# A change to a kernel

A Trainium2 kernel in raw Bass. Each change is traced through the code before it is run; then its result is given, and at the end why.

## The inputs

From the reference program:

~~~python
D_MODEL = 1024
BATCH = 1
SEQ = 256
DEPTH = 1
N_MEM = 256
D_MIX = D_MODEL
DN_HEADS = 4
DN_HEAD_DIM = 128
DN_WIDTH = DN_HEADS * DN_HEAD_DIM
CONV_WIDTH = 4
CHUNK = 64
S5_WIDTH = D_MIX - DN_WIDTH
S5_CH_PER_GROUP = 16
S5_GROUPS = S5_WIDTH // S5_CH_PER_GROUP
S5_STATE = 64
X_HEADS = 4
X_HEAD_DIM = D_MODEL // X_HEADS
D_FF = -(-8 * D_MODEL // (3 * 256)) * 256
EPS = 1e-6
OFF_Q = 0
OFF_K = OFF_Q + DN_WIDTH
OFF_V = OFF_K + DN_WIDTH
OFF_Z = OFF_V + DN_WIDTH
OFF_A = OFF_Z + DN_WIDTH
OFF_B = OFF_A + DN_HEADS
OFF_U = OFF_B + DN_HEADS
D_IN = OFF_U + S5_WIDTH
DEPTH_2 = 2
HEAD_DIM = 64
N_HEADS = D_MODEL // HEAD_DIM
N_SB_HEADS = N_HEADS // 2
N_MOBA_HEADS = N_HEADS - N_SB_HEADS
N_FOX_HEADS = N_HEADS
Q_BLOCK = 128
MOBA_BLOCK = 256
MOBA_TOPK = 3
ROPE_THETA = 10000.0
MEM_LEN = 256
XA_HEADS = 4
XA_HEAD_DIM = 64
XA_DIM = XA_HEADS * XA_HEAD_DIM
D_FF_2 = 2816
CONV_WIDTH_2 = 3
RMS_EPS = 1e-6
NEG_INF = -1e9
N_EVEN = (DEPTH_2 + 1) // 2
N_ODD = DEPTH_2 // 2
def setup_inputs(seed=0):
    out = dict(first_inputs(seed))
    for name, value in second_inputs(seed + 1).items():
        if name != "x":
            out[name + "_2"] = value
    return out
def setup_inputs(seed=0):
    import zlib
    import numpy as np
    out = dict(_drawn_inputs(seed))
    spreads = {}
    factors = {'norm_mix_g': 3.097,
     'dn_norm_g': 4.849,
     's5_a_re': 8.0,
     's5_a_im': 3.014,
     's5_b_re': 4.348,
     's5_b_im': 4.272,
     's5_c_re': 4.276,
     's5_c_im': 4.274,
     's5_log_dt': 3.15,
     's5_b_glu': 8.0,
     'norm_x_g': 8.0,
     'norm_mem_g': 8.0,
     'norm_ffn_g': 3.123,
     'norm_mix_g_2': 3.486,
     'norm_xa_g_2': 8.0,
     'norm_mem_g_2': 8.0,
     'norm_ffn_g_2': 2.951,
     'ffn_conv_b_2': 2.914,
     'final_norm_g_2': 2.791}
    for name, (base, spread) in spreads.items():
        noise = np.random.default_rng([zlib.crc32(name.encode()), seed]).standard_normal(out[name].shape)
        drawn = base * np.exp(spread * noise) if base else spread * noise
        out[name] = __import__('jax').numpy.asarray(drawn.astype(out[name].dtype))
    for name, factor in factors.items():
        out[name] = (out[name] * factor).astype(out[name].dtype)
    return out
~~~

## The kernel

This version passes the check below. Parts that the changes do not touch are left out, as marked.

~~~python
from contextlib import ExitStack
import numpy as np
import concourse.bass as bass
from concourse import mybir
P = 128
T = 256
D = 1024
KD = D // P
TT = T // P
F32, F32R, BF16, I32 = mybir.dt.float32, mybir.dt.float32r, mybir.dt.bfloat16, mybir.dt.int32
ACT = mybir.ActivationFunctionType
ALU = mybir.AluOpType
AX = mybir.AxisListType
EPS = 1e-6
NF = 22
# ... lines 16 to 29 left out
FIRST, _n = {}, 0
for _name, _kind, _k, _m in LINEARS:
    FIRST[_name] = _n
# ... lines 33 to 49 left out
MEM2B_AT = {6 + m: m for m in range(KD)}
# ... lines 51 to 109 left out
    def inc(self, label, *events, by=1):
        sem = self.sem(label)
        self.counts[label] += by
        for e in events:
            assert e not in self.events, e
            self.events[e] = (label, self.counts[label])
        return sem, by
    def at(self, event):
        if self.known is None:
            return self.sem("first_pass"), 1
        label, value = self.known[event]
        return self.sem(label), value
# ... lines 122 to 130 left out
def build(nc, io, known):
    with ExitStack() as ctx:
        sig = Signals(nc, ctx, known)
        inc, at, last = sig.inc, sig.at, sig.last
        def sb(name, shape, dt=F32):
            return ctx.enter_context(nc.sbuf_tensor(name, shape, dt))
        RAW = sb("w_raw", [P, RAW_SLOTS, 1024])
        WHI = sb("w_hi", [P, SPLIT_SLOTS, 1024], F32R)
        WLO = sb("w_lo", [P, SPLIT_SLOTS, 1024], F32R)
        H = sb("h", [P, KD, T])
        AH, AL = sb("a_hi", [P, KD, T], F32R), sb("a_lo", [P, KD, T], F32R)
        BH, BL = sb("b_hi", [P, KD, T], F32R), sb("b_lo", [P, KD, T], F32R)
        K1, V1 = sb("k1", [P, KD, T]), sb("v1", [P, TT, D])
        KM, VM = sb("k_mem2", [P, 2, 2, T]), sb("v_mem2", [P, 2, TT, T])
        PARS, CONS = sb("pars", [P, PAR_COLS]), sb("cons", [P, CON_COLS])
        BFC = sb("bf_consts", [P, 2, P], BF16)
        FOX_SEL = sb("fox_selector", [P, 16], BF16)
# ... lines 148 to 154 stand in the diff
        PS = ctx.enter_context(nc.psum_tensor("banks", [P, 8, 512], F32))
        bank = [PS[:, i, :] for i in range(8)]
# ... lines 157 to 165 left out
        def par(name, i=0, rows=slice(0, P), n=1):
            return PARS[rows, PAR[name] + i:PAR[name] + i + n]
# ... lines 168 to 172 left out
        def sel(h, lo, n, w=P):
# ... lines 174 to 180 left out
        A = (AH, AL)
        B = (BH, BL)
# ... lines 183 to 194 left out
        MEM1, MEM2 = area(12800, KD, T), area(14848, KD, T)
# ... lines 196 to 212 left out
        FS = area(9728, 6, T)
# ... lines 214 to 224 left out
        def _(sp):
            sp.dma_start(PARS[:], io["pars"]).then_inc(*inc("pars_landed", "pars", by=16))
            sp.dma_start(H[:], io["x"]).then_inc(*inc("x_landed", "x", by=16))
            for s in range(SLOTS):
# ... lines 229 to 235 left out
                if s == 5:
                    sp.dma_start(MEM1, io["mem1"]).then_inc(*inc("mem1_landed", "mem1", by=16))
                    sp.dma_start(MEM2, io["mem2"]).then_inc(*inc("mem2_landed", "mem2", by=16))
                if s == FIRST["ffn0"] + 8:
                    sp.wait_ge(*at(("h", "f0", 0)))
# ... lines 241 to 246 left out
            for c in range(2):
                m = slice(c * KD // 2, (c + 1) * KD // 2)
                sp.wait_ge(*at(("out", m.stop - 1)))
                sp.dma_start(io["out"][:, m, :], H[:, m, :]).then_inc(*inc("out_stored", ("stored", c), by=16))
            sp.wait_ge(*at(("stored", 1)))
        @block.tensor
        def _(pe):
# ... lines 254 to 265 left out
            def three(out, w, x, start, stop, weights_move=False, check=False):
                for n, (wi, xi) in enumerate(((0, 0), (0, 1), (1, 0))):
# ... lines 268 to 270 left out
            def blocks(s, b, n=1):
                c = slice(b * P, (b + n) * P)
# ... lines 273 to 279 stand in the diff
                order = [(k + 4) % 8 for k in range(8)] if name == "w_out" else range(K)
                for n, k in enumerate(order):
                    b = m * K + k
                    s = FIRST[name] + b // 8
                    if (m * K + n) % 8 == 0:
                        slot_ready(s)
                    if m == 0:
                        if sums:
                            sums(k)
                        pe.wait_ge(*at(x_ready(k)))
                    ins = three(out, blocks(s, b % 8), pair(x, k), n == 0, n == K - 1)
# ... lines 291 to 296 stand in the diff
                s = FIRST[name] + j
                slot_ready(s)
                for b in range(8 * j // w, 8 * (j + 1) // w):
# ... lines 300 to 302 left out
                    if nh == 0:
                        pe.wait_ge(*at(x_ready(k)))
                    for tt in range(TT):
# ... lines 306 to 308 left out
                        ev = ([("slot", s)] if b * w % 8 + w == 8 and tt == TT - 1 else [])
# ... lines 310 to 312 left out
            def tok(name, x, x_ready):
                for j in range(SHAPE[name][0] * SHAPE[name][1] // 8):
                    tok_slot(name, j, x, x_ready)
            def mean_square(tag, m, out=None):
                pe.wait_ge(*at(("sq", tag, m)))
                ins = mm(bank[2][:, 0:T] if out is None else out, con("ones_d", P), SQ[:, sq_slot(tag, m), :],
                         start=m == 0 and tag != "mem1", stop=m == KD - 1,
                         skip_group_check=tag in ("mem1", "mem2"))
                ins.then_inc(*inc("sums_done", ("sum", tag, m)))
            def rstd_cols(tag, src, b=bank[2]):
                pe.wait_ge(*at(("r", tag)))
# ... lines 324 to 332 stand in the diff
            def s5_turn():
                pe.wait_ge(*at("s5_bb"))
# ... lines 335 to 369 left out
            def delta_l2(i):
                if i == 0:
                    pe.wait_ge(*at(("rc", "mem1")))
# ... lines 373 to 446 left out
            for s, (name, j) in enumerate(STEPS):
                x, ready = {"w_in": (A, "x"), "m_k1": (B, "mem2b"), "m_v1": (B, "mem2b"), "m_k0": (A, "mem2a"),
# ... lines 449 to 525 left out
            def residual(name, x, x_ready):
                for m in range(KD):
                    fm(name, m, x, x_ready)
# ... lines 529 to 568 left out
            def values(tag, h, dims, v, causal, ready, probs):
                pe.wait_ge(*at(ready))
                grp = h // 2 if dims == 64 else h
                if dims == 256 or h % 2 == 0:
                    if grp >= 2:
                        pe.wait_ge(*at(("o_free", tag, grp - 2)))
                    elif tag == "moba":
                        pe.wait_ge(*at(("o_free", "sb", grp + 2)))
                o = bank[6 + grp % 2]
                for dt in range(max(1, dims // P)):
                    for kt in range(TT):
# ... lines 580 to 582 left out
                            o[:, dt * T + lo_t:(dt + 1) * T]
                        ins = mm(out, v[:, kt, c:c + min(dims, P)], probs(h, kt)[:, lo_t:T],
# ... lines 585 to 591 stand in the diff
                s = FIRST[name]
                for f in range(NF + 1):
                    if f < NF:
                        for g in range(2):
                            t = acc_take()
                            out = bank[t % 2][:, 0:T]
# ... lines 598 to 607 stand in the diff
                        pe.wait_ge(*at(("act_lo", tag, f - 1)))
                        for m in range(KD):
                            ins = three(bank[4 + m // 2][:, m % 2 * T:m % 2 * T + T], blocks(s, m),
                                        pair(B, (f - 1) % 3), f == 1 and m % 2 == 0, f == NF, check=True)
                            if f == NF and m % 2 and m < KD - 1:
                                ins.then_inc(*inc("product_done", (name, "bank", m // 2)))
                        ins.then_inc(*inc("product_done", ("slot", s), (name, "down", f - 1),
                                                      *([(name, "bank", 3)] if f == NF else [])))
                        s += 1
            ffn("ffn0", "f0")
            def sums_mx0(k):
                mean_square("fin1", k)
                mean_square("mx0", k, bank[3][:, 0:T])
# ... lines 621 to 637 left out
            for i in range(8 + 3):
                if i < 8:
# ... lines 640 to 648 left out
                    mm(s[:, T:T + P], KF[rows, tile, P:T], QF[rows, tile, P:T], start=False, stop=True,
                       skip_group_check=True).then_inc(*inc("scores_done", ("s", "sb", h)))
                if i >= 3:
                    values("sb", i - 3, 64, VF, True, ("sb_a", i - 3),
# ... lines 653 to 660 left out
                    mm(s[:, T:T + P], con("n_tri", P), M[:, T:T + P], start=False, stop=True,
                       skip_group_check=True).then_inc(*inc("turned_done", ("sb_cum", h)))
# ... lines 663 to 669 stand in the diff
            for name in ("fox_q", "fox_k"):
                for m in range(KD):
                    fm(name, m, A, lambda k: ("a_lo", "mx1", k),
                       (lambda k: mean_square("mx1", k)) if name == "fox_q" else None)
            fm("fox_f", 0, A, lambda k: ("a_lo", "mx1", k))
            rstd_cols("mx1", R)
            tok("fox_v", A, lambda k: ("a_lo", "mx1", k))
# ... lines 677 to 683 stand in the diff
            for m in range(KD):
                mean_square("fin2", m)
        @block.scalar
        def _(act):
            do = nc.scalar.activation
            done = [0]
            def ahead(s):
                while done[0] <= min(s + SPLIT_SLOTS - 1, SLOTS - 1):
                    n = done[0]
                    act.wait_ge(*at(("w_raw", n)))
                    if n >= SPLIT_SLOTS:
                        act.wait_ge(*at(("slot", n - SPLIT_SLOTS)))
                    do(WHI[:, n % SPLIT_SLOTS, :], RAW[:, n % RAW_SLOTS, :], ACT.Copy).then_inc(
# ... lines 697 to 702 left out
            def square(tag, m, src, ready, scale=1.0):
                act.wait_ge(*at(ready))
                if ("sq_used", tag, m) in sq_before:
                    act.wait_ge(*at(sq_before["sq_used", tag, m]))
                dst = SS if m == 0 and tag in SUMMED else SQ[:, sq_slot(tag, m), :]
                do(dst, src, ACT.Square, scale=scale).then_inc(*inc("squares", ("sq", tag, m)))
            def hi(tag, m, x, src, ready, after=None, key="a_hi"):
                act.wait_ge(*at(ready))
# ... lines 711 to 716 stand in the diff
                act.wait_ge(*at(("r_ln", tag)))
                do(dst, dst, ACT.Exp, scale=-0.5).then_inc(*inc("rstd", ("r", tag)))
# ... lines 719 to 721 left out
            def s5_trig():
                act.wait_ge(*at("s5_turns"))
                do(SMALL[:, 96:112], SMALL[:, 80:96], ACT.Abs).then_inc(*inc("s5_act", "s5_abs"))
                do(SMALL[:, 112:128], SMALL[:, 80:96], ACT.Sin, scale=SIN_2PI)
                do(SMALL[:, 144:160], SMALL[:, 80:96], ACT.Sin, scale=SIN_2PI / 2)
                act.wait_ge(*at("s5_abs"))
                do(SMALL[:, 128:144], SMALL[:, 96:112], ACT.Sin, scale=-SIN_2PI, bias=par("half_pi")).then_inc(
# ... lines 729 to 731 left out
            do(SMALL[:, 0:16], par("log_dt", n=16), ACT.Exp).then_inc(*inc("s5_act", "s5_dt"))
            do(SMALL[0:4, 504:505], par("a_log", rows=slice(0, 4)), ACT.Exp).then_inc(*inc("s5_act", "exp_a_log"))
            silu_set()
# ... lines 735 to 741 stand in the diff
            ahead(-1)
            ln_exp()
# ... lines 744 to 747 left out
            do(CIM, CIM, ACT.Copy, scale=-1.0).then_inc(*inc("s5_act", "s5_cneg"))
            def s5_tables(n):
# ... lines 750 to 753 left out
                do(ei_, TR, ACT.Sin, scale=SIN_2PI).then_inc(*inc("s5_act", ("s5_ei", n)))
                do(er_, TR, ACT.Abs).then_inc(*inc("s5_act", ("s5_eabs", n)))
                act.wait_ge(*at(("s5_eabs", n)))
                do(er_, er_, ACT.Sin, scale=-SIN_2PI, bias=half_pi_c).then_inc(*inc("s5_act", ("s5_e", n)))
            def conv_first(c):
                act.wait_ge(*at(("xs", c)))
                do(QKV[:, c, :], XS[:, c % 2, :], ACT.Copy, scale=par("conv_w", 36 + c)).then_inc(
                    *inc("conv_act", ("tap3", c)))
            def conv_silu(c):
                act.wait_ge(*at(("conv", c)))
                do(QKV[:, c, :], QKV[:, c, :], ACT.Silu).then_inc(*inc("conv_act", ("qkv", c)))
            def tok_out(name, nh, dst, i):
                w = min(SHAPE[name][1], 4) * P
                for tt in range(TT):
                    act.wait_ge(*at((name, nh, tt)))
                    freed = [("acc", ACC_OF[name] + 2 * nh + tt)] if nh == 0 or name == "x_v" else []
                    do(dst[:, tt, nh * w:(nh + 1) * w], tok_bank(name, nh, tt)[:, 0:w], ACT.Copy,
                       scale=RC[:, i, tt:tt + 1]).then_inc(*inc("tok_out", (name, "out", nh, tt), *freed))
# ... lines 772 to 786 left out
            def delta_l2_norm(i):
# ... lines 788 to 790 left out
                do(RN, turn[("l2", i)][0].rearrange("p (a b) -> p a b", a=2), ACT.Ln, bias=eps_c, scale=-1.0).then_inc(
                    *inc("delta_act", ("free", ("l2", i))))
                act.wait_ge(*last("delta_act"))
                do(RN, RN, ACT.Exp, scale=-0.5).then_inc(*inc("delta_act", ("rn", i)))
            def delta_gate_rows():
                act.wait_ge(*at("ab"))
                do(SMALL[0:4, 160:416], GATE[0:4, 0, :], ACT.Abs, bias=par("dt_bias", rows=slice(0, 4))).then_inc(
                    *inc("delta_act"))
                act.wait_ge(*last("delta_act"))
                do(SMALL[0:4, 160:416], SMALL[0:4, 160:416], ACT.Exp, scale=-1.0).then_inc(*inc("delta_act"))
# ... lines 801 to 813 left out
            def delta_ys(l):
                for half in range(2):
                    b = turn[("y", l, half)][0].rearrange("p (a b) -> p a b", a=4)
                    act.wait_ge(*at(("y", l, half)))
                    do(YB[:, 4 * half:4 * half + 4, :], b, ACT.Copy).then_inc(
                        *inc("delta_act", ("ys", l, half), ("free", ("y", l, half))))
            def delta_rhs():
                for half in range(2):
# ... lines 822 to 824 left out
                    for i in range(4):
                        h, c = 2 * half + i // 2, i % 2
                        ins = do(RHS[:, 2 * h + c, :], b[:, i * P:(i + 1) * P], ACT.Copy,
                                 scale=SMALL[:, 420 + 8 * c + 4 + h:420 + 8 * c + 5 + h])
                    ins.then_inc(*inc("delta_act", ("rhs", half), ("free", ("vt", half))))
                act.wait_ge(*at("kt"))
                for h in range(4):
                    ins = do(KDEC[:, h, :], turn["kt"][0][:, h * P:(h + 1) * P], ACT.Copy,
                             scale=SMALL[:, 436 + h:437 + h])
                ins.then_inc(*inc("delta_act", "kdec", ("free", "kt")))
            for s, (name, j) in enumerate(STEPS):
# ... lines 836 to 842 left out
                if s in MEM_SUMS_AT:
                    m = MEM_SUMS_AT[s]
                    square("mem2", m, MEM2[:, m, :], "mem2")
# ... lines 846 to 861 stand in the diff
                if s == 25:
                    act.wait_ge(*at("ab"))
# ... lines 864 to 872 left out
                if name in ("m_v0", "m_v1") and j == 1:
                    act.wait_ge(*at(("rc", "mem2")))
                    tok_out(name, 0, VM[:, int(name[3]), :, :], 2)
                if name == "x_v" and j % 4 == 3:
                    act.wait_ge(*at(("rc", "mem1")))
# ... lines 878 to 890 left out
            def glu_out(m):
# ... lines 892 to 894 left out
                do(SG[:, m, :], bank[t % 2][:, 0:T], ACT.Sigmoid,
                   bias=par("b_glu", m)).then_inc(*inc("delta_act", ("sg", m), ("acc", t)))
            def delta_on(i):
# ... lines 898 to 903 left out
                do(ORN[:, i % 2, :], ORN[:, i % 2, :], ACT.Exp, scale=-0.5).then_inc(*inc("delta_act", ("orn", i)))
            glu_out(0)
            act.wait_ge(*at("s1"))
            do(S1, turn["s1"][0].rearrange("p (a b) -> p a b", a=4), ACT.Copy).then_inc(
                *inc("delta_act", "s1s", ("free", "s1")))
            glu_out(1)
            for c in range(2):
# ... lines 911 to 913 left out
                do(OT[:, :, c * P:(c + 1) * P], turn[("o", c)][0].rearrange("p (a b) -> p a b", a=4),
                   ACT.Copy).then_inc(*inc("delta_act", ("ot", c), ("free", ("o", c))))
# ... lines 916 to 924 left out
            delta_on(3)
            for m in range(4):
# ... lines 927 to 938 stand in the diff
            def plain(name, K=8):
                for s in range(FIRST[name], FIRST[name] + K * SHAPE[name][1] // 8):
                    ahead(s)
            def attention(tag, heads, dims, causal, out0=0):
                ln_exp()
                for i in range(heads + 4):
# ... lines 945 to 957 left out
                    if 2 <= i < heads + 2:
# ... lines 959 to 963 left out
                        if causal:
                            do(PROBT[:, h % 2, 0, :], b[:, 0:T], ACT.Copy)
                            ins = do(PROBT[:, h % 2, 1, P:T], b[:, T + P:2 * T], ACT.Copy)
                        else:
                            ins = do(PROBT[:, h % 2, :, :], b[:, :].rearrange("p (a b) -> p a b", a=2), ACT.Copy)
                        ins.then_inc(*inc("probs_turned", ("pt", tag, h)))
            def values_hi(tag, h, dims, out0):
# ... lines 971 to 974 left out
                n = max(1, dims // P)
# ... lines 976 to 986 stand in the diff
                    if f < NF:
                        for g in range(2):
                            ahead(s)
                            s += 1
                            if conv is not None:
                                act.wait_ge(*at(("fs", tag, f, g)))
                                if f >= 2:
                                    act.wait_ge(*at(("fa", tag, f - 2)))
                                do(FC[:, 2 * (f % 2) + g, :], FS[:, 2 * (f % 3) + g, :], ACT.Identity,
                                   scale=par(f"cw{conv}", 88 + g * NF + f), bias=par(f"cb{conv}", g * NF + f)).then_inc(
                                    *inc("ffn_conv_first", ("fc", tag, f, g)))
                        buf = FS[:, 2 * (f % 3), :] if conv is None else FC[:, 2 * (f % 2), :]
                        act.wait_ge(*at(("fs", tag, f, 0) if conv is None else ("fcv", tag, f, 0)))
                        do(buf, buf, ACT.Silu).then_inc(*inc("ffn_silu", ("silu", tag, f)))
                    if f:
                        ahead(s)
                        s += 1
                    if f < NF:
                        act.wait_ge(*at(("fa", tag, f)))
                        if f >= 3:
# ... lines 1007 to 1023 stand in the diff
            do(MR2, MR2, ACT.Exp, scale=-0.5).then_inc(*inc("rstd", "mx0_second"))
            ahead(FIRST["ab_q"] + 1)
# ... lines 1026 to 1029 left out
            do(COS, COS, ACT.Sin, scale=-1.0, bias=half_pi_c).then_inc(*inc("rope_act", "cos"))
            plain("ab_q")
            plain("ab_k")
            tok_all("ab_v", VF, "mx0", 0)
            ln_exp()
            for i in range(8 + 4):
# ... lines 1036 to 1039 left out
                if i < 8:
                    h = i
                    act.wait_ge(*at(("s", "sb", h)))
                    if h >= 3:
                        act.wait_ge(*at(("o", "sb", h - 3)))
# ... lines 1045 to 1047 left out
                    do(a, a, ACT.Exp, scale=-1.0).then_inc(*inc("sb_act"))
                    act.wait_ge(*last("sb_act"))
                    do(a, a, ACT.Ln, bias=one_c).then_inc(*inc("sb_act", ("sb_ln", h)))
# ... lines 1051 to 1061 stand in the diff
            for s in range(2):
                ahead(FIRST["fox_v"] + s)
# ... lines 1064 to 1066 left out
            do(CK[0:96, :], CK[0:96, :], ACT.Exp, scale=-1.0).then_inc(*inc("rope_act"))
            act.wait_ge(*last("rope_act"))
# ... lines 1069 to 1079 stand in the diff
            done = [0]
            def ahead(s):
                while done[0] <= min(s + SPLIT_SLOTS - 1, SLOTS - 1):
                    n = done[0]
                    if not lo_on_pool(n):
                        dve.wait_ge(*at(("w_hi", n)))
                        v.tensor_tensor(WLO[:, n % SPLIT_SLOTS, :], RAW[:, n % RAW_SLOTS, :],
                                        WHI[:, n % SPLIT_SLOTS, :].bitcast(F32), ALU.subtract).then_inc(
                            *inc("w_lo_made", ("w_lo", n)))
                    done[0] += 1
# ... lines 1090 to 1102 stand in the diff
                    *inc("input_lo", (key[1], tag, m)))
            def acc_bank(t):
# ... lines 1105 to 1107 left out
            a_re, a_im = par("a_re", n=16), par("a_im", n=16)
            v.tensor_tensor(den, a_re, a_re, ALU.mult)
            step(v.tensor_tensor(SMALL[:, 208:224], a_im, a_im, ALU.mult))
# ... lines 1111 to 1121 stand in the diff
            turns, mag = SMALL[:, 80:96], SMALL[:, 240:256]
            def s5_channel_major():
                dve.wait_ge(*at("s5_turned"))
# ... lines 1125 to 1127 left out
            def s5_arg(n):
# ... lines 1129 to 1133 left out
                step(v.tensor_scalar(TI, TI, ROUND, None, ALU.subtract), label="s5_vec")
# ... lines 1135 to 1161 left out
            def conv(c):
                dve.wait_ge(*at(("tap3", c)))
                for j in (1, 2, 3):
# ... lines 1165 to 1168 left out
                    else:
                        ins.then_inc(*inc("conv_vec", ("conv", c)))
            dve.wait_ge(*at(("r", "x")))
            def w_in_out(m):
                dve.wait_ge(*at(("w_in", m)))
# ... lines 1174 to 1180 left out
                if 6 <= m < 16:
                    dve.wait_ge(*at(("conv", m - 6)))
# ... lines 1183 to 1192 left out
            def scaled(name, m, dst, r, scale=1.0):
                t = ACC_OF[name] + m
                dve.wait_ge(*at((name, m)))
                v.scalar_tensor_tensor(dst, acc_bank(t), scale, r, ALU.mult, ALU.mult).then_inc(
# ... lines 1197 to 1221 left out
            def delta_cols():
# ... lines 1223 to 1227 left out
                for half in range(2):
# ... lines 1229 to 1235 left out
                    v.tensor_tensor(SMALL[:, 436 + 2 * half:438 + 2 * half], g_last, COL[:, 2 * half:2 * half + 2],
                                    ALU.subtract).then_inc(*inc("delta_vec", ("dt_arg", half)))
# ... lines 1238 to 1268 left out
            def delta_first():
                for half in range(2):
                    hs = slice(4 * half, 4 * half + 4)
                    dve.wait_ge(*at(("bk", 0, half)))
                    v.tensor_tensor(XT[:, hs, :], id4, DT[:, hs, :], ALU.subtract).then_inc(
                        *inc("delta_vec", ("xt", 0, half)))
                    dve.wait_ge(*at(("y", 0, half)))
                    v.tensor_tensor(X[:, hs, :], id4, four(("y", 0, half)), ALU.subtract).then_inc(
                        *inc("delta_vec", ("x", 1, half), ("free", ("y", 0, half))))
            def delta_x(l):
                for half in range(2):
                    hs = slice(4 * half, 4 * half + 4)
                    dve.wait_ge(*at(("p1", l, half)))
                    if l < 6:
                        dve.wait_ge(*at(("p2", l, half)))
                        v.tensor_tensor(X[:, hs, :], X[:, hs, :], four(("p2", l, half)), ALU.subtract).then_inc(
# ... lines 1285 to 1309 stand in the diff
                    s5_arg(ARG_AT[s])
# ... lines 1311 to 1314 left out
                if name == "w_in":
# ... lines 1316 to 1390 left out
            def residual(name, tag, g):
                K, M = SHAPE[name]
                for m in range(KD):
                    ahead(FIRST[name] + (m * K + K - 1) // 8)
                    t = ACC_OF[name] + m
# ... lines 1396 to 1407 stand in the diff
                        h = i
                        o = 448 + 8 * (h % 2)
# ... lines 1410 to 1431 left out
            def values_lo(tag, h, dims, out0):
# ... lines 1433 to 1438 left out
                src = bank[6 + grp % 2][:, 0:n * T].rearrange("p (a b) -> p a b", a=n)
                v.tensor_tensor(BL[:, s, :], src, BH[:, s, :].bitcast(F32), ALU.subtract).then_inc(
# ... lines 1441 to 1451 left out
            def ffn(name, tag, tag_next, g_next, conv=None):
# ... lines 1453 to 1456 left out
                for f in range(NF + 1):
                    if f < NF:
# ... lines 1459 to 1483 left out
                        src = (FS[:, 2 * (f % 3), :], FS[:, 2 * (f % 3) + 1, :]) if conv is None else \
                            (FC[:, 2 * (f % 2), :], FC[:, 2 * (f % 2) + 1, :])
                        v.tensor_tensor(FA[:, f % 2, :], src[0], src[1], ALU.mult).then_inc(
# ... lines 1487 to 1490 left out
                    if f < NF:
                        dve.wait_ge(*at(("act_hi", tag, f)))
                        v.tensor_tensor(BL[:, f % 3, :], FA[:, f % 2, :], BH[:, f % 3, :].bitcast(F32),
                                        ALU.subtract).then_inc(*inc("ffn_act_lo", ("act_lo", tag, f)))
                for m in range(KD):
                    if m % 2 == 0:
# ... lines 1497 to 1508 stand in the diff
            step(v.tensor_tensor(MR2, MR1, bank[3][:, 0:T], ALU.mult))
            step(v.tensor_tensor(MR2, MR2, MR1, ALU.mult), "mx0_arg")
            ahead(FIRST["ab_q"])
# ... lines 1512 to 1515 left out
            step(v.tensor_scalar(RT, RT, ROUND, None, ALU.subtract))
# ... lines 1517 to 1520 left out
            v.tensor_tensor(R, MR1, MR2, ALU.mult).then_inc(*inc("vector_step", ("r", "mx0")))
# ... lines 1522 to 1528 left out
            dve.wait_ge(*at(("r", "mx0")))
# ... lines 1530 to 1597 left out
            dve.wait_ge(*at(("r", "fin2")))
            for m in range(KD):
                v.scalar_tensor_tensor(H[:, m, :], H[:, m, :], par("g2_fin", m), R[:], ALU.mult, ALU.mult).then_inc(
                    *inc("h_made", ("out", m)))
        @block.gpsimd
        def _(pool):
# ... lines 1604 to 1662 left out
            def lo_part(n):
                if lo_on_pool(n):
                    pool.wait_ge(*at(("w_hi", n)))
                    g.tensor_tensor(WLO[:, n % SPLIT_SLOTS, :], RAW[:, n % RAW_SLOTS, :],
                                    WHI[:, n % SPLIT_SLOTS, :].bitcast(F32), ALU.subtract).then_inc(
# ... lines 1668 to 1715 left out
def attention_inputs(tag):
# ... lines 1717 to 1721 left out
    if tag == "sb":
# ... lines 1723 to 1729 left out
for _name, _kind, _k, _m in LINEARS:
    ACC_OF[_name] = _n
    _n += 4 if _name == "x_v" else 2 if _kind == "tok" else 2 * NF if _kind == "ffn" else _m
# ... lines 1733 to 1739 stand in the diff
_reader = {}
for _t, _m in _seq:
    _sum = ("sum", _t, KD - 1 if _t in SUMMED else _m)
    if (_t, _m) == ("xa", 0):
        _reader.update({0: ("on", 2), 1: ("on", 3)})
    _buf = "summed" if _t in SUMMED and _m == 0 else sq_slot(_t, _m)
# ... lines 1746 to 1756 stand in the diff
def tok_blocks(w):
    k, m = w.shape
# ... lines 1759 to 1770 left out
def kernel(**inputs):
# ... lines 1772 to 1774 left out
    w_in = a["w_in"][0]
# ... lines 1776 to 1846 left out
~~~

## The check

Each version is built for the chip and then run in the instruction-level simulator with its race detector on. The run must end, and the outputs must be finite and agree with the reference within bounds. A version can fail by a data race, a semaphore race, a deadlock, NaN or inf, wrong values, a read of memory that it has not written, or a refusal by the build. The simulator fills memory that was never written with NaN and refuses most reads of bytes that still belong to an earlier tile.

## Change 1, to the kernel above

~~~diff
--- before.py
+++ after.py
@@ -148,7 +148,6 @@
         R, MR1, MR2 = (sb(n, [P, T])[:] for n in ("rstd", "mem_rstd1", "mem_rstd2"))
         RC = sb("rstd_cols", [P, 3, TT])
         SQ = sb("squares", [P, 2, T])
-        HG = sb("gained", [P, 2, T])
         SMALL = sb("small", [P, 512])
         ARENA_COLS = 18944
         ARENA = sb("arena", [P, ARENA_COLS])
@@ -273,7 +272,7 @@
                 return WHI[:, s % SPLIT_SLOTS, c], WLO[:, s % SPLIT_SLOTS, c]
             def pair(x, k, cols=slice(0, T)):
                 return x[0][:, k, cols], x[1][:, k, cols]
-            def fm(name, m, x, x_ready, sums=None):
+            def fm(name, m, x, x_ready, sums=None, whole_sum=None):
                 K = SHAPE[name][0]
                 t = acc_take()
                 out = bank[t % 2][:, 0:T]
@@ -291,6 +290,8 @@
                     ev = ([("slot", s)] if (m * K + n) % 8 == 7 else []) + ([(name, m)] if n == K - 1 else [])
                     if ev:
                         ins.then_inc(*inc("product_done", *ev))
+                if m == 0 and whole_sum:
+                    whole_mean_square(whole_sum)
             def tok_slot(name, j, x, x_ready):
                 K, M = SHAPE[name]
                 w = min(M, 4)
@@ -324,9 +325,7 @@
                 for tt in range(TT):
                     ins = tp(b[:, T + 32 * tt:T + 32 * tt + 32], src[0:32, tt * P:tt * P + P], ident[0:32, 0:32])
                 ins.then_inc(*inc("sums_done", ("rc_ps", tag)))
-            def whole_mean_square(tag, k):
-                if k < KD - 1:
-                    return
+            def whole_mean_square(tag):
                 pe.wait_ge(*at(("ssq", tag, KD - 1)))
                 mm(bank[2][:, 0:T], con("ones_d", P), SS, start=True, stop=True).then_inc(
                     *inc("sums_done", ("sum", tag, KD - 1)))
@@ -585,7 +584,7 @@
                                  start=kt == 0, stop=kt == TT - 1)
                 ins.then_inc(*inc("values_done", ("o", tag, h)))
             for m in range(KD):
-                fm("x_q", m, A, lambda k: ("a_lo", "xa", k), lambda k: whole_mean_square("xa", k))
+                fm("x_q", m, A, lambda k: ("a_lo", "xa", k), whole_sum="xa")
             attention("xa", 4, 256, QF, K1, V1, False)
             residual("x_o", B, lambda k: ("att_in", "xa", k))
             def ffn(name, tag):
@@ -598,10 +597,11 @@
                             slot_ready(s)
                             for k in range(KD):
                                 if f == 0 and g == 0:
-                                    whole_mean_square(tag, k)
                                     pe.wait_ge(*at(("a_lo", tag, k)))
                                 ins = three(out, blocks(s, k), pair(A, k), k == 0, k == KD - 1)
                             ins.then_inc(*inc("product_done", ("slot", s), (name, f, g)))
+                            if f == 0 and g == 0:
+                                whole_mean_square(tag)
                             s += 1
                     if f:
                         slot_ready(s)
@@ -663,7 +663,7 @@
             attention("moba", 8, 64, QF[:, 4:8, :], KF[:, 4:8, :], VF[:, :, 512:1024], True)
             residual("ab_o", B, lambda k: ("att_in", "sb" if k < 4 else "moba", k % 4))
             for m in range(2):
-                fm("m_q0", m, A, lambda k: ("a_lo", "xa0", k), lambda k: whole_mean_square("xa0", k))
+                fm("m_q0", m, A, lambda k: ("a_lo", "xa0", k), whole_sum="xa0")
             attention("xa0", 4, 64, QF, KM[:, 0, :, :], VM[:, 0, :, :], False)
             residual("m_o0", B, lambda k: ("att_in", "xa0", k))
             ffn("ffn1", "f1")
@@ -677,7 +677,7 @@
             attention("fox", 16, 64, QF, KF, VF, True, bias=True)
             residual("fox_o", B, lambda k: ("att_in", "fox", k))
             for m in range(2):
-                fm("m_q1", m, A, lambda k: ("a_lo", "xa1", k), lambda k: whole_mean_square("xa1", k))
+                fm("m_q1", m, A, lambda k: ("a_lo", "xa1", k), whole_sum="xa1")
             attention("xa1", 4, 64, QF, KM[:, 1, :, :], VM[:, 1, :, :], False)
             residual("m_o1", B, lambda k: ("att_in", "xa1", k))
             ffn("ffn2", "f2")
@@ -711,6 +711,11 @@
                 if after:
                     act.wait_ge(*at(after))
                 do(x[0][:, m, :], src, ACT.Copy).then_inc(*inc("input_hi", (key, tag, m)))
+            def hi_gained(tag, m, x, src, g, ready, after=None):
+                act.wait_ge(*at(ready))
+                if after:
+                    act.wait_ge(*at(after))
+                do(x[0][:, m, :], src, ACT.Copy, scale=par(g, m)).then_inc(*inc("input_hi", ("a_hi", tag, m)))
             def rstd(tag, dst, src=None, scale=1.0, rows=slice(0, P)):
                 act.wait_ge(*at(("sum", tag, KD - 1)))
                 do(dst, bank[2][:, 0:T] if src is None else src, ACT.Ln, bias=eps_c).then_inc(*inc("rstd", ("r_ln", tag)))
@@ -735,7 +740,7 @@
             s5_trig()
             for m in range(KD):
                 square("x", m, H[:, m, :], "x")
-                hi("x", m, A, HG[:, m % 2, :], ("hg", "x", m))
+                hi_gained("x", m, A, H[:, m, :], "g_mix", "x")
                 if m == 1:
                     ahead(-2)
                     act.wait_ge(*at("cons"))
@@ -846,16 +851,16 @@
                     square("mem1", m, MEM1[:, m, :], "mem1")
                 if s in MEM2B_AT:
                     m = MEM2B_AT[s]
-                    hi("mem2b", m, B, HG[:, m % 2, :], ("hg", "mem2b", m))
+                    hi_gained("mem2b", m, B, MEM2[:, m, :], "g2_mem1", "mem2")
                 if s == 15:
                     ln_exp()
                     rstd("mem2", MR2, bank[5][:, 0:T])
                     rstd("mem1", MR1, bank[5][:, T:2 * T])
                     silu_set()
                 for m in MEM2A_AT.get(s, ()):
-                    hi("mem2a", m, A, HG[:, m % 2, :], ("hg", "mem2a", m), after=("slot", FIRST["w_in"] + 20))
+                    hi_gained("mem2a", m, A, MEM2[:, m, :], "g2_mem0", "mem2", after=("slot", FIRST["w_in"] + 20))
                 for m in MEM1_AT.get(s, ()):
-                    hi("mem1", m, B, HG[:, m % 2, :], ("hg", "mem1", m), after=("slot", FIRST["m_v1"] + 1))
+                    hi_gained("mem1", m, B, MEM1[:, m, :], "g_mem", "mem1", after=("slot", FIRST["m_v1"] + 1))
                 if s == 21:
                     act.wait_ge(*at(("z", 3)))
                     do(Z, Z, ACT.Silu).then_inc(*inc("conv_act", "silu_z"))
@@ -927,12 +932,12 @@
                 hi("mix", 4 + m, B, YS[:, m, :], ("y_g", m), after=("slot", FIRST["x_k"] + 7), key="mix_hi")
             for m in range(4):
                 hi("mix", m, B, OT[:, m, :], ("o_n2", m), key="mix_hi")
-            def residual(name, tag):
+            def residual(name, tag, g):
                 K, M = SHAPE[name]
                 for m in range(KD):
                     ahead(FIRST[name] + (m * K + K - 1) // 8)
+                    hi_gained(tag, m, A, H[:, m, :], g, ("h", tag, m))
                     square(tag, m, H[:, m, :], ("h", tag, m))
-                    hi(tag, m, A, HG[:, m % 2, :], ("hg", tag, m))
                 ahead(FIRST[name] + K * M // 8)
                 ln_exp()
                 rstd(tag, R)
@@ -976,11 +981,11 @@
                 src = bank[6 + grp % 2][:, 0:n * T].rearrange("p (a b) -> p a b", a=n)
                 do(BH[:, out0 + grp * n:out0 + (grp + 1) * n, :], src, ACT.Copy).then_inc(
                     *inc("values_hi", ("o_hi", tag, grp)))
-            residual("w_out", "xa")
+            residual("w_out", "xa", "g_x")
             plain("x_q")
             attention("xa", 4, 256, False)
-            residual("x_o", "f0")
-            def ffn(name, tag, tag_next, conv=None):
+            residual("x_o", "f0", "g_ffn")
+            def ffn(name, tag, tag_next, g_next, conv=None):
                 silu_set()
                 s = FIRST[name]
                 for f in range(NF + 1):
@@ -1007,17 +1012,17 @@
                             act.wait_ge(*at((name, "down", f - 3)))
                         do(BH[:, f % 3, :], FA[:, f % 2, :], ACT.Copy).then_inc(*inc("ffn_act_hi", ("act_hi", tag, f)))
                 for m in range(KD):
+                    if g_next:
+                        hi_gained(tag_next, m, A, H[:, m, :], g_next, ("h", tag_next, m))
                     if tag_next == "mx0":
                         square("fin1", m, H[:, m, :], ("h", tag_next, m))
                         square("mx0", m, H[:, m, :], ("h", tag_next, m), par("g_fin", m))
                     else:
                         square(tag_next, m, H[:, m, :], ("h", tag_next, m))
-                    if tag_next != "fin2":
-                        hi(tag_next, m, A, HG[:, m % 2, :], ("hg", tag_next, m))
                 ahead(s)
                 ln_exp()
                 rstd("fin1" if tag_next == "mx0" else tag_next, MR1 if tag_next == "mx0" else R)
-            ffn("ffn0", "f0", "mx0")
+            ffn("ffn0", "f0", "mx0", "g_both")
             act.wait_ge(*at("mx0_arg"))
             do(MR2, MR2, ACT.Ln, bias=eps_c).then_inc(*inc("rstd", "mx0_ln"))
             act.wait_ge(*at("mx0_ln"))
@@ -1051,11 +1056,11 @@
                 if i >= 4:
                     values_hi("sb", i - 4, 64, 0)
             attention("moba", 8, 64, True, 4)
-            residual("ab_o", "xa0")
+            residual("ab_o", "xa0", "g2_xa0")
             plain("m_q0")
             attention("xa0", 4, 64, False)
-            residual("m_o0", "f1")
-            ffn("ffn1", "f1", "mx1", conv=0)
+            residual("m_o0", "f1", "g2_ffn0")
+            ffn("ffn1", "f1", "mx1", "g2_mix1", conv=0)
             plain("fox_q")
             plain("fox_k")
             plain("fox_f")
@@ -1069,11 +1074,11 @@
             do(CK[0:96, :], CK[0:96, :], ACT.Ln, bias=one_c[0:96, :]).then_inc(*inc("rope_act", "fox_ln"))
             tok_all("fox_v", VF, "mx1", 0)
             attention("fox", 16, 64, True)
-            residual("fox_o", "xa1")
+            residual("fox_o", "xa1", "g2_xa1")
             plain("m_q1")
             attention("xa1", 4, 64, False)
-            residual("m_o1", "f2")
-            ffn("ffn2", "f2", "fin2", conv=1)
+            residual("m_o1", "f2", "g2_ffn1")
+            ffn("ffn2", "f2", "fin2", None, conv=1)
         @block.vector
         def _(dve):
             v = nc.vector
@@ -1090,13 +1095,10 @@
             def step(ins, *events, label="vector_step"):
                 ins.then_inc(*inc(label, *events))
                 dve.wait_ge(*last(label))
-            def gain(tag, m, src, g, ready=None):
-                if ready:
-                    dve.wait_ge(*at(ready))
-                if ("hg_used", tag, m) in hg_before:
-                    dve.wait_ge(*at(hg_before["hg_used", tag, m]))
-                v.tensor_scalar(HG[:, m % 2, :], src, par(g, m), None, ALU.mult).then_inc(
-                    *inc("gained", ("hg", tag, m)))
+            def lo_gained(tag, m, x, src, g):
+                dve.wait_ge(*at(("a_hi", tag, m)))
+                v.scalar_tensor_tensor(x[1][:, m, :], src, par(g, m), x[0][:, m, :].bitcast(F32),
+                                       ALU.mult, ALU.subtract).then_inc(*inc("input_lo", ("a_lo", tag, m)))
             def lo(tag, m, x, src, key=("a_hi", "a_lo")):
                 dve.wait_ge(*at((key[0], tag, m)))
                 v.tensor_tensor(x[1][:, m, :], src, x[0][:, m, :].bitcast(F32), ALU.subtract).then_inc(
@@ -1111,11 +1113,8 @@
             step(v.tensor_tensor(den, den, SMALL[:, 208:224], ALU.add))
             v.reciprocal(den, den).then_inc(*inc("vector_step", "s5_den"))
             v.tensor_tensor(par("g_both", n=8), par("g_fin", n=8), par("g2_mix0", n=8), ALU.mult)
-            for m in range(KD + 1):
-                if m < KD:
-                    gain("x", m, H[:, m, :], "g_mix", "x")
-                if m:
-                    lo("x", m - 1, A, HG[:, (m - 1) % 2, :])
+            for m in range(KD):
+                lo_gained("x", m, A, H[:, m, :], "g_mix")
                 if m == 2:
                     ahead(-2)
             ahead(0)
@@ -1285,25 +1284,14 @@
                             *inc("delta_vec", ("x", l + 1, half), ("free", ("p2", l, half))))
                     v.tensor_tensor(XT[:, hs, :], XT[:, hs, :], four(("p1", l, half)), ALU.subtract).then_inc(
                         *inc("delta_vec", ("xt", l, half), ("free", ("p1", l, half))))
-            def input_part(tag, m, x, src, g):
-                if m < KD:
-                    gain(tag, m, src[:, m, :], g, tag[0:4])
-                if m:
-                    lo(tag, m - 1, x, HG[:, (m - 1) % 2, :])
             for s, (name, j) in enumerate(STEPS):
                 ahead(s)
                 if s in MEM2B_AT:
-                    input_part("mem2b", MEM2B_AT[s], B, MEM2, "g2_mem1")
-                if s - 1 in MEM2B_AT and MEM2B_AT[s - 1] == KD - 1:
-                    input_part("mem2b", KD, B, MEM2, "g2_mem1")
+                    lo_gained("mem2b", MEM2B_AT[s], B, MEM2[:, MEM2B_AT[s], :], "g2_mem1")
                 for m in MEM2A_AT.get(s, ()):
-                    input_part("mem2a", m, A, MEM2, "g2_mem0")
-                    if m == KD - 1:
-                        input_part("mem2a", KD, A, MEM2, "g2_mem0")
+                    lo_gained("mem2a", m, A, MEM2[:, m, :], "g2_mem0")
                 for m in MEM1_AT.get(s, ()):
-                    input_part("mem1", m, B, MEM1, "g_mem")
-                    if m == KD - 1:
-                        input_part("mem1", KD, B, MEM1, "g_mem")
+                    lo_gained("mem1", m, B, MEM1[:, m, :], "g_mem")
                 if 6 <= s < 18:
                     conv(s - 6)
                 if s in ARG_AT:
@@ -1396,12 +1384,11 @@
                     dve.wait_ge(*at((name, m)))
                     step(v.tensor_tensor(H[:, m, :], H[:, m, :], acc_bank(t), ALU.add),
                          ("h", tag, m), ("acc", t), label="h_made")
-                    gain(tag, m, H[:, m, :], g)
                     if m:
+                        lo_gained(tag, m - 1, A, H[:, m - 1, :], g)
                         square_sum(tag, m - 1)
-                        lo(tag, m - 1, A, HG[:, (m - 1) % 2, :])
+                lo_gained(tag, KD - 1, A, H[:, KD - 1, :], g)
                 square_sum(tag, KD - 1)
-                lo(tag, KD - 1, A, HG[:, (KD - 1) % 2, :])
             def attention(tag, heads, dims, causal, out0=0):
                 for i in range(heads + 5):
                     if i < heads:
@@ -1497,12 +1484,10 @@
                         dve.wait_ge(*at((name, "bank", m // 2)))
                     step(v.tensor_tensor(H[:, m, :], H[:, m, :], bank[4 + m // 2][:, m % 2 * T:m % 2 * T + T], ALU.add),
                          ("h", tag_next, m), label="h_made")
-                    if g_next:
-                        gain(tag_next, m, H[:, m, :], g_next)
-                        if m:
-                            lo(tag_next, m - 1, A, HG[:, (m - 1) % 2, :])
+                    if g_next and m:
+                        lo_gained(tag_next, m - 1, A, H[:, m - 1, :], g_next)
                 if g_next:
-                    lo(tag_next, KD - 1, A, HG[:, (KD - 1) % 2, :])
+                    lo_gained(tag_next, KD - 1, A, H[:, KD - 1, :], g_next)
             ffn("ffn0", "f0", "mx0", "g_both")
             dve.wait_ge(*at(("r", "fin1")))
             dve.wait_ge(*at(("sum", "mx0", KD - 1)))
@@ -1733,7 +1718,7 @@
 def sq_slot(tag, m):
     return {"mem2": 0, "mem1": 1, "fin1": 0, "mx0": 1}.get(tag, m % 2)
 SUMMED = ("xa", "f0", "xa0", "f1", "xa1", "f2")
-sq_before, hg_before = {}, {}
+sq_before = {}
 _seq = [("x", m) for m in range(KD)] + [(t, m) for m in range(KD) for t in ("mem2", "mem1")]
 for _tag in ("xa", "f0", "mx0", "xa0", "f1", "mx1", "xa1", "f2", "fin2"):
     _seq += [(t, m) for m in range(KD) for t in (("fin1", "mx0") if _tag == "mx0" else (_tag,))]
@@ -1746,11 +1731,6 @@
     if _buf in _reader:
         sq_before["sq_used", _t, _m] = _reader[_buf]
     _reader[_buf] = _sum if _t not in SUMMED or _m == 0 else ("ssq", _t, _m)
-_tags = ["x", "mem2b", "mem2a", "mem1", "xa", "f0", "mx0", "xa0", "f1", "mx1", "xa1", "f2"]
-_seq = [(t, m) for t in _tags for m in range(KD)]
-for _i, (_t, _m) in enumerate(_seq):
-    if _i >= 2:
-        hg_before["hg_used", _t, _m] = ("a_lo", *_seq[_i - 2])
 def fm_blocks(w):
     k, m = w.shape
     return w.reshape(k // P, P, m // P, P).transpose(2, 0, 1, 3).reshape(-1, P, P)
~~~

### Trace

1. The hunks, in order:
 - SBUF buffer `HG` goes.
 - `fm` gains `whole_sum`; `whole_mean_square(tag)` now runs after product m = 0, and in `ffn` after f = 0, g = 0 (bank 2, `SS`).
 - `x_q`, `m_q0` and `m_q1` use it.
 - ACT gains `hi_gained` (source times `par(g, m)` into `AH`/`BH`), used for x, mem2b, mem2a, mem1, the residuals and the ffn tails. In the last two it now stands before `square`.
 - DVE loses `gain` and `input_part`, and gains `lo_gained`. The x loop becomes `for m in range(KD)` with `ahead(-2)` still at m == 2.
 - `hg_before` and its loop go.

2. Operands. `do(x[0][:, m, :], src, ACT.Copy, scale=par(g, m))` has a [P, 1] scale, the form `conv_first` has. `scalar_tensor_tensor` computes src*g - hi: both tensor inputs lie in SBUF at partition 0 and the scalar is [P, 1]. The Trainium skill (VectorE page) warns of hangs when two SBUF inputs start in different quadrants; here both start in quadrant 0. The values agree with the old hi and lo to fp32 rounding.

3. Gains on ACT. Does `par("g_both")` reach ACT ordered? DVE writes it early without an increment. ACT reads it after `("h", "mx0", m)`, an increment of a much later DVE instruction, with several completed `step` waits between. The Trainium skill calls the VectorE queue strict FIFO, and the later steps wait on completions. The other gains come with `pars`, which ACT already uses in `par("log_dt", n=16)`. The unseen DVE residual calls name their own gains; nothing printed contradicts the ACT names.

4. Writes of H against the new ACT reads. In a residual ACT now does hi m, then square m, so `a_hi` no longer covers the square. The DVE `square_sum(tag, KD - 1)` supplies `ssq`, and R comes from `rstd` after every square, so the next rewrite of H is later. For fin2, `dve.wait_ge(*at(("r", "fin2")))` precedes the final writes.

5. Writes of A. Old: hi waited for `hg`, itself after `h`. New: it waits for `("h", tag, m)`, which DVE issues after `(name, m)` of PE. PE matmuls complete in program order, so earlier readers of A are finished. mem2a and mem1 keep their `after` slots. For mem2 and mem1, DVE reads the source after `a_hi`, and ACT made that after the DMA event.

6. Moved whole sum. For x_q: product m = 0 needs slot FIRST and `a_lo` 0..7, then `ssq` 7. DVE makes `a_lo` 7 and then `ssq` 7 with no wait on PE's x_q. ACT splits through `FIRST["w_out"]`+8+SPLIT_SLOTS-1 before it blocks in `rstd`. `ins` has already been incremented before the sum is issued. No cycle appears. Bank 2 is written later than before, never earlier.

7. Residual, m = 0, 1, 7. DVE: h 0; then h 1, lo 0, `square_sum` 0; at the end h 7, lo 6, sum 6, lo 7, sum 7. ACT at m = 2 waits for the reader of buffer 0, given by DVE no later than the pass it needs. ACT makes hi m before square m, so lo m never depends on that square. This closes.

8. The x prologue keeps the opposite ACT order: `square("x", m, ...)` and then `hi_gained("x", m, ...)`. Can the removed one-trip lag matter here? In `sq_before`, x uses SQ slot m % 2, and x is not in SUMMED. x0 registers reader ("sum", "x", 0) for slot 0, so x2 gets `sq_used` = ("sum", "x", 0). ACT therefore cannot start square x2, nor hi x2 behind it, before PE's first mean square.

9. When is ("sum", "x", 0) made? `mean_square` is called as `sums(k)` inside `fm`, after `if (m * K + n) % 8 == 0: slot_ready(s)`. For the first w_in block, if the sums are passed this way, PE first needs slot 0 with both w_hi 0 and w_lo 0. ACT supplies w_hi 0 in `ahead(-2)` at m == 1, just before square x2. The PE call for x lies in left-out lines, as do `slot_ready` and `lo_on_pool`.

10. DVE before the change:
 - trip 0: gain 0.
 - trip 1: gain 1, lo 0.
 - trip 2: gain 2 (waits for a_lo 0), lo 1 (waits for a_hi 1), then `ahead(-2)`.
 Nothing waited for a_hi 2, so w_lo 0 was made, PE could do sum x0, and square x2 went on. The old position is the last one before such a cycle.

11. DVE after the change:
 - trip 0: waits for a_hi 0.
 - trip 1: waits for a_hi 1.
 - trip 2: `dve.wait_ge(*at(("a_hi", "x", 2)))`, and only then `ahead(-2)`.
 a_hi x2 stands on ACT behind square x2, square x2 waits for sum x0, and sum x0 stands on PE behind slot 0. Slot 0's w_lo comes from the DVE `ahead(-2)` that has not been reached. The circle is DVE, ACT, PE, DVE, and no schedule breaks it.

12. What could open the circle? Slot 0's low part made on Pool (`lo_on_pool(0)` true), or x sums issued by PE before its first `slot_ready`. Both are in unprinted lines. The printed structure (ACT's split at m == 1, DVE's after lo 1) fits a design in which slot 0 must be ready before square x2.

13. mem2b has the same removed lag: at s = 6 DVE now waits for a_hi mem2b 0 in the same step, before `conv(0)` and `s5_arg`. ACT waits placed earlier in step s (lines 836 to 842) are unprinted, so this stays open. mem2a and mem1 had a same-step wait already for m = 7.

14. No race or wrong value was found. The prologue circle would be met first, certain on every schedule if slot 0 is split by DVE and the x sums go through `fm`. The forecast is a deadlock at the third x tile, with the unseen Pool share as the main doubt.

Verdict before the run: it deadlocks (chance of passing: 35 in 100).

### Result

The version deadlocked.

~~~text
DeadlockException: Deadlock detected!
simulate(): machine quiescent with 28 timeline(s) still parked — deadlock:
  core 0 I-11164: parked on SemWait { wait: SyncWait { sync_type: semaphore, id: 123, ant_name: Some("sums_done"), wait_mode: sem_ge_imm, wait_value: Some(1), wait_reg: None }, receive_overhead_ns: 8 }
  core 0 I-14046: parked on SemWait { wait: SyncWait { sync_type: semaphore, id: 153, ant_name: Some("input_hi"), wait_mode: sem_ge_imm, wait_value: Some(3), wait_reg: None }, receive_overhead_ns: 7 }
  core 0 I-17313: parked on SemWait { wait: SyncWait { sync_type: semaphore, id: 121, ant_name: Some("w_hi_made"), wait_mode: sem_ge_imm, wait_value: Some(4), wait_reg: None }, receive_overhead_ns: 35 }
[cut]
~~~

## Trying a fix

Steps 8 to 11 found it: ACT is parked at `sums_done` 1 (square x2), DVE at `input_hi` 3 (a_hi x2). The `w_hi_made` 4 wait likely belongs to Pool; PE's is likely cut. Step 13's lost lag needs the same care.

~~~diff
--- before.py
+++ after.py
@@ -1115,7 +1115,7 @@
             v.tensor_tensor(par("g_both", n=8), par("g_fin", n=8), par("g2_mix0", n=8), ALU.mult)
             for m in range(KD):
-                lo_gained("x", m, A, H[:, m, :], "g_mix")
                 if m == 2:
                     ahead(-2)
+                lo_gained("x", m, A, H[:, m, :], "g_mix")
             ahead(0)
             turns, mag = SMALL[:, 80:96], SMALL[:, 240:256]
@@ -1287,10 +1287,12 @@
             for s, (name, j) in enumerate(STEPS):
                 ahead(s)
-                if s in MEM2B_AT:
-                    lo_gained("mem2b", MEM2B_AT[s], B, MEM2[:, MEM2B_AT[s], :], "g2_mem1")
+                if s - 1 in MEM2B_AT:
+                    lo_gained("mem2b", MEM2B_AT[s - 1], B, MEM2[:, MEM2B_AT[s - 1], :], "g2_mem1")
                 for m in MEM2A_AT.get(s, ()):
-                    lo_gained("mem2a", m, A, MEM2[:, m, :], "g2_mem0")
+                    for k in range(max(m - 1, 0), KD if m == KD - 1 else m):
+                        lo_gained("mem2a", k, A, MEM2[:, k, :], "g2_mem0")
                 for m in MEM1_AT.get(s, ()):
-                    lo_gained("mem1", m, B, MEM1[:, m, :], "g_mem")
+                    for k in range(max(m - 1, 0), KD if m == KD - 1 else m):
+                        lo_gained("mem1", k, B, MEM1[:, k, :], "g_mem")
                 if 6 <= s < 18:
                     conv(s - 6)
~~~

DVE again makes slot 0's low part after lo 1 and before it waits for a_hi x2, so PE can make sum x0 and ACT can pass square x2. The mem2b, mem2a and mem1 low parts return to the places they had in the passing version, so they add no wait there. What remains is a race hidden by the deadlock: the unincremented `g_both` write now read by ACT, or an overwrite of MEM1 or MEM2 in unprinted lines. Chance of passing: 84 in 100.

The patched version passed the check.

The run confirms that the split moved before `lo_gained` of x2 cures the deadlock; the patched version was not run on a chip. The feared race over `g_both` or the memory tiles was not reported. The three memory hunks were never tested alone and guess at left-out ACT waits: nothing shows that they were needed. They give up low parts made in the same step as their hi tiles. `HG` stays gone.

## Why change 1 failed

The rule comes from the code: each engine's stream runs in order, and waits that form a circle can never be met. Before the change `lo` ran one trip behind `gain`, and that lag protected the split pinned to `if m == 2`.

The waits are program semaphores, so a chip would hang too (not run). The Trainium skill's page on debugging hangs names unsatisfiable semaphore waits as a cause.

The trace in hindsight. The forecast was right, and by the real cause: step 11 decided it, built on steps 8 to 10.

Step 7 goes wrong in "waits for the reader of buffer 0, given by DVE". For xa0 at m = 2, slot 0 was last used by fin1, so the reader is `("sum", "fin1", 7)`, which PE gives. The conclusion there stands, since that sum precedes the xa0 residual.

Steps 9 and 12 rested on left-out lines: the PE x sums, `slot_ready` and `lo_on_pool`. The deadlock settles that neither escape in step 12 opened the circle. Step 13's doubt about mem2b stays open: the patched version brings the lag back there, so its pass does not test the same-step wait. The 35 per cent for a pass leaned on those unseen lines.

To carry over. When a software-pipelined loop loses its one-trip lag, recheck every call pinned to a trip number: find which event each engine now needs before that call, and whether another engine needs the call's output to give that event.
